# A change to a kernel

A Trainium2 kernel in raw Bass. Each change is traced through the code before it is run; then its result is given, and at the end why.

## The inputs

From the reference program:

~~~python
D_MODEL = 1024
BATCH = 1
SEQ = 256
DEPTH = 1
N_MEM = 256
HEAD_DIM = 64
FOX_HEADS = D_MODEL // HEAD_DIM
FOX_W = FOX_HEADS * HEAD_DIM
SB_HEADS = D_MODEL // HEAD_DIM
SB_W = SB_HEADS * HEAD_DIM
LRU_W = D_MODEL
LRU_BLOCKS = D_MODEL // HEAD_DIM
LRU_BW = LRU_W // LRU_BLOCKS
LRU_CONV = 4
LRU_C = 8.0
MEM_HEADS = 4
MEM_HD = D_MODEL // MEM_HEADS
MEM_W = MEM_HEADS * MEM_HD
N_BRANCH = 4
BRANCH_W = D_MODEL
D_FF = ((8 * D_MODEL // 3 + 255) // 256) * 256
FFN_CONV = 3
Q_BLOCK = 128
EPS = 1e-6
N_IN = 3 * FOX_W + FOX_HEADS + 2 * LRU_W + 3 * SB_W + MEM_W + N_BRANCH * D_MODEL
DEPTH_2 = 2
GRID_W = 64
CTX_LEN = 256
BRANCH_W_2 = 512
NA_HEADS = 8
NA_DH = BRANCH_W_2 // NA_HEADS
NA_WIN_R = 8
NA_WIN_C = 16
DA_HEADS = 4
DA_DH = 64
DA_VD = 2 * DA_DH
DA_QK = DA_HEADS * 2 * DA_DH
GM_GROUPS = 4
GM_CHUNK = 128
GM_GW = BRANCH_W_2 // GM_GROUPS
N_BRANCH_2 = 3
N_EXPERTS = 16
EC_CAPACITY = 2
EXPERT_FF = 1024
ROPE_THETA = 10000.0
ROPE_AXIS = DA_DH // 2
N_MOD = 6
def setup_inputs(seed=0):
    out = dict(first_inputs(seed))
    for name, value in second_inputs(seed + 1).items():
        if name != "x":
            out[name + "_2"] = value
    return out
def setup_inputs(seed=0):
    import zlib
    import numpy as np
    out = dict(_drawn_inputs(seed))
    spreads = {}
    factors = {'attn_norm_g': 5.416,
     'mem_norm_g': 8.0,
     'fox_q_norm_g': 8.0,
     'fox_k_norm_g': 8.0,
     'lru_conv_b': 4.619,
     'lru_b_a': 21.411,
     'lru_b_x': 8.0,
     'mem_q_norm_g': 8.0,
     'mem_k_norm_g': 8.0,
     'b_gate': 8.0,
     'ffn_norm_g': 4.198,
     'ffn_conv_b': 8.0,
     'g_norm1_2': 3.32,
     'g_norm2_2': 4.277,
     'na_rpb_2': 25.742,
     'da_lam_q1_2': 7.172,
     'da_lam_k1_2': 8.0,
     'da_lam_q2_2': 5.335,
     'da_lam_k2_2': 43.196,
     'da_subln_g_2': 25.078,
     'gm_ln_g_2': 5.86,
     'gm_ln_b_2': 8.0,
     'gm_b_s_2': 3.535}
    for name, (base, spread) in spreads.items():
        noise = np.random.default_rng([zlib.crc32(name.encode()), seed]).standard_normal(out[name].shape)
        drawn = base * np.exp(spread * noise) if base else spread * noise
        out[name] = jnp.asarray(drawn.astype(out[name].dtype))
    for name, factor in factors.items():
        out[name] = (out[name] * factor).astype(out[name].dtype)
    return out
~~~

## The kernel

This version passes the check below. Parts that the changes do not touch are left out, as marked.

~~~python
import math
from contextlib import ExitStack
import numpy as np
import concourse.bass as bass
from concourse import mybir
F32 = mybir.dt.float32
F32R = mybir.dt.float32r
ACT = mybir.ActivationFunctionType
ALU = mybir.AluOpType
AX = mybir.AxisListType
P = 128
D = 1024
DC = D // P
T = 256
# ... lines 15 to 19 left out
LAYERS = 2
BW = 512
BC = BW // P
NA_HEADS = BW // HD
EXPERTS = 16
CAP = 2 * T // EXPERTS
MODC = 6 * DC
GRID = 64
# ... lines 28 to 30 left out
R = 6
LOAD_TURN = R * 2 // math.gcd(R, 2)
PIECE = 1024
WORDS = 2 * PIECE
AHEAD = 3
# ... lines 36 to 40 left out
CONSTS = {}
# ... lines 42 to 45 left out
    CONSTS[_name] = (_at, _at + _n)
    _at += _n
N_CONST = _at
# ... lines 49 to 61 left out
    PAR2[_name] = (_at, _at + _n)
    _at += _n
# ... lines 64 to 80 stand in the diff
MERGE_PIECES = 3 * 2 * (TILE + BC * 512) // PIECE + 2 * TILE // PIECE
MIX_PIECES = (8 * TILE + 3 * 2 * (TILE + BC * 512) + 2 * TILE) // PIECE
# ... lines 83 to 89 stand in the diff
def _mark():
    at = 22 * 4
    def steps(part, slots, split):
        nonlocal at
        for slot in slots:
            at += split
            if ada_step(part, slot):
                RAW[at:at + 2] = ADA
                at += 2
                if ada_step(part, slot)[2] == DC - 1:
                    ADA_LAST[ada_step(part, slot)[:2]] = at - 1
    steps(0, range(32), 2)
    at += BLOCK_PIECES - 22 * 4 - 64
    for layer in range(LAYERS):
        at += MIX_PIECES - MERGE_PIECES
        if layer == 0:
            steps(1, range(DC), 0)
        at += MERGE_PIECES
# ... lines 108 to 119 stand in the diff
def _mark_low():
    split = np.array(SPLIT_AT)
    block = 226
    layer = MIX_PIECES
    for lo, hi in ((24, 40), (88, 152), *((block + l * layer + 12, block + l * layer + 32) for l in range(LAYERS)),
                   (block + 32, block + 35)):
        GPS_LOW[split[lo:hi]] = True
_mark_low()
class Cursor:
# ... lines 129 to 134 left out
        self.ring = list(range(NB))
        self.turn = 0
# ... lines 137 to 142 left out
    def base(self, kind):
        return self.rounds.get(kind, 0)
    def add(self, kind, n):
        self.rounds[kind] = self.base(kind) + n
    def piece_use(self, piece, k=0, unit=1, period=4):
        v = unit * (piece // period + k)
        return v if self.i is None else v + self.i * (unit * (self.pieces_per // period))
    def split_use(self, piece, k=0):
        v = int(SPLIT_NO[piece]) // 4 + k
        return v if self.i is None else v + self.i * (self.pieces_per // 4)
    def place(self, g):
# ... lines 154 to 163 left out
        self.ring, self.turn = list(banks), 0
# ... lines 165 to 172 left out
    def bank(self, g=None):
# ... lines 174 to 183 left out
def build(nc, a, out):
    ctx = ExitStack()
    with ctx:
        sb = lambda name, shape: ctx.enter_context(nc.sbuf_tensor(name, shape, F32))
        sem = lambda name: ctx.enter_context(nc.semaphore(name))
        with ExitStack() as place:
            ring = place.enter_context(nc.sbuf_tensor("ring", [P, R, WORDS], F32))
            WK = place.enter_context(nc.sbuf_tensor("WK", [P, WK_WORDS], F32))
            hi_place = place.enter_context(nc.sbuf_tensor("hi_place", [P, 2, WORDS], F32))
            A_place = place.enter_context(nc.sbuf_tensor("A_place", [P, 2, DC, 2 * T], F32))
            const = place.enter_context(nc.sbuf_tensor("const", [P, N_CONST], F32))
        ring_lo = ctx.enter_context(nc.sbuf_tensor("ring_lo", [P, R, WORDS], F32R))
        WKR = ctx.enter_context(nc.sbuf_tensor("WKR", [P, WK_WORDS], F32R))
        piece_hi = ctx.enter_context(nc.sbuf_tensor("piece_hi", [P, 4, PIECE], F32R))
# ... lines 198 to 200 left out
        XT = sb("XT", [P, DC, 2 * T])
# ... lines 202 to 210 left out
        ps = ctx.enter_context(nc.psum_tensor("ps", [P, 8, 512], F32))
        def cst(name):
            lo, hi = CONSTS[name]
# ... lines 214 to 223 left out
        sb_mask = const_r[:, CONSTS["sb_mask"][0]:CONSTS["sb_mask"][1]]
        ROWS = const[:, CONSTS["causal"][0]:CONSTS["causal"][0] + 512]
        def wk(at, *shape):
            n = int(np.prod(shape))
            v = WK[:, at:at + n]
            if len(shape) == 1:
                return v
            names = "abcd"[:len(shape)]
            return v.rearrange(f"p ({' '.join(names)}) -> p {' '.join(names)}",
                               **{x: s for x, s in zip(names[1:], shape[1:])})
        def f32(x):
            return x.bitcast(F32)
        landed = [sem(f"landed{s}") for s in range(R)]
        hi_done = [sem(f"hi_done{j}") for j in range(4)]
        lo_done = [sem(f"lo_done{j}") for j in range(4)]
# ... lines 239 to 245 stand in the diff
        const_load = sem("const_load")
        stored = sem("stored")
# ... lines 248 to 283 left out
        moe_h = sem("moe_h")
        moe_g = sem("moe_g")
# ... lines 286 to 289 left out
        moe_y = sem("moe_y")
# ... lines 291 to 320 left out
        h2_lo = sem("h2_lo")
# ... lines 322 to 337 left out
        def barrier(eng, cur):
# ... lines 339 to 342 left out
            eng.drain().then_inc(stage_done, 1)
            cur.stage += 1
            eng.wait_ge(stage_done, 4 * cur.stage)
        def split_hi(act, cur):
            no, slot, at = int(SPLIT_NO[cur.s]), cur.s // 2 % R, cur.s % 2 * PIECE
            act.wait_ge(landed[slot], cur.piece_use(cur.s, 1, 16, 2 * R))
            if no >= 4:
                old = SPLIT_AT[no - 4]
                assert cur.i is None or old == cur.s - 4
                act.wait_ge(piece_used[old % 4], cur.piece_use(old, 1))
            nc.scalar.activation(piece_hi[:, no % 4, :], ring[:, slot, at:at + PIECE], ACT.Copy).then_inc(hi_done[no % 4], 1)
            cur.s += 1
        def split_lo(eng, cur):
            no, slot, at = int(SPLIT_NO[cur.s]), cur.s // 2 % R, cur.s % 2 * PIECE
            eng.wait_ge(hi_done[no % 4], cur.split_use(cur.s, 1))
            to, of, hi = ring_lo[:, slot, at:at + PIECE], ring[:, slot, at:at + PIECE], f32(piece_hi[:, no % 4, :])
            if cur.who == "dve":
                nc.vector.tensor_tensor(to, of, hi, ALU.subtract).then_inc(lo_done[no % 4], 1)
            else:
                nc.gpsimd.tensor_tensor(to, of, hi, ALU.subtract).then_inc(lo_done[no % 4], 1)
# ... lines 363 to 368 left out
                    cur.s += 1
        def split_ahead(eng, cur):
# ... lines 371 to 377 stand in the diff
                elif cur.who == "dve":
                    if GPS_LOW[cur.s]:
                        cur.s += 1
                    else:
                        split_lo(eng, cur)
                else:
                    return
        def next_piece(eng, cur, n=1):
            for _ in range(n):
                assert RAW[cur.p] == SPLIT
                cur.p += 1
                whole = RAW[cur.p] == ADA and RAW[cur.p + 2] == ADA
                while RAW[cur.p] == ADA:
                    cur.p += 1
                if not whole:
                    split_ahead(eng, cur)
        def raw_piece(pe, cur):
            slot, at = cur.p // 2 % R, cur.p % 2 * PIECE
            assert RAW[cur.p]
# ... lines 397 to 417 stand in the diff
            pe.wait_ge(lo_done[j], cur.split_use(cur.p, 1))
            cur.p += 1
            return piece_hi[:, j, :], ring_lo[:, slot, at:at + PIECE]
        def three(out_, l, r, first, last):
            nc.tensor.matmul(out_, l[0], r[0], start=first, stop=False)
            nc.tensor.matmul(out_, l[0], r[1], start=False, stop=False)
            return nc.tensor.matmul(out_, l[1], r[0], start=False, stop=last)
        def idle_products(pe, n, out_):
            for _ in range(n):
                nc.tensor.matmul(out_, ident, const[:, 0:2 * P], start=True, stop=True)
# ... lines 428 to 432 left out
        def bank_parts(pe, cur, parts, turn=False):
            b = cur.bank()
            if cur.taken_before():
                pe.wait_ge(bank_free[b], cur.bank_use())
            for rows, at, n, pairs in parts:
                for k, (l, r) in enumerate(pairs):
                    if turn:
                        last = nc.tensor.transpose(ps[0:rows, b, at:at + n], l, r)
                    else:
                        last = nc.tensor.matmul(ps[0:rows, b, at:at + n], l, r,
                                                start=(k == 0), stop=(k == len(pairs) - 1))
            last.then_inc(bank_full[b], 1)
            cur.g += 1
        def read_bank(eng, cur, mine, op, piece=False):
            b = cur.bank()
            if mine:
                eng.wait_ge(bank_full[b], cur.bank_use(1))
                if piece:
                    eng.sem_inc(piece_used[cur.p % 4], 1)
# ... lines 452 to 455 left out
        def skip_fm(eng, cur, banks, kc=DC):
            for j in range(banks):
                read_bank(eng, cur, False, None, piece=(kc == DC or j % 2 == 1))
        def fm_banks(pe, cur, moving, n, banks, kc=DC, ready=None):
            for c in range(banks):
# ... lines 461 to 463 left out
                for k in range(kc):
                    block = c * kc + k
                    if block % 8 == 0:
                        hi, lo = piece_of(pe, cur)
# ... lines 468 to 471 left out
                    if block % 8 == 7 and k < kc - 1:
                        last.then_inc(piece_used[(cur.p - 1) % 4], 1)
# ... lines 474 to 477 left out
        def tm_piece(pe, cur, t0, tt, j):
            banks = [cur.bank(cur.g + m) for m in range(tt)]
            hi, lo = piece_of(pe, cur)
# ... lines 481 to 490 left out
            if j < 3:
                last.then_inc(piece_used[(cur.p - 1) % 4], 1)
# ... lines 493 to 497 left out
        def copies(eng, who, cur, dst, banks, n, scale=1.0, func=None, tm=False, first=0, passed=0):
# ... lines 499 to 510 left out
        def split_x_act(act, cur, groups):
            for src_, hi in groups:
                nc.scalar.activation(hi, src_, ACT.Copy).then_inc(x_hi, 1)
            cur.add("x", len(groups))
        def split_x_dve(dve, cur, groups):
            for n, (src_, hi, lo) in enumerate(groups):
                dve.wait_ge(x_hi, cur.base("x") + n + 1)
                nc.vector.tensor_tensor(lo, src_, f32(hi), ALU.subtract).then_inc(x_lo, 1)
# ... lines 519 to 546 left out
        def att_pe(pe, cur, at, also=lambda slot: None, idle_n=(0, 0)):
# ... lines 548 to 551 left out
            def scores(r):
# ... lines 553 to 557 left out
                for qt in range(2):
                    for a in range(2):
                        pairs = at["qk"](r, a, qt)
# ... lines 561 to 564 left out
            def turn(r, j):
# ... lines 566 to 616 left out
        def att_act(act, cur, steps, at, also=lambda slot: None):
# ... lines 618 to 633 left out
            def copy(r, j):
                act.wait_ge(att_turned, CREDIT + cbase + r * len(chunks) + j + 1)
                act.wait_ge(att_y, CREDIT + base + r)
                if nk > T:
                    dst, src = pt_all[:, chunks[j][0], :, :], ps[:, 4:6, :]
                    dst = dst.rearrange("p (b k) q -> p b (k q)", b=2)
                elif len(chunks[j]) == 2:
                    dst, src = pt_all[:, 0:2, 0:2, :].rearrange("p a k q -> p a (k q)"), ps[:, 4:6, :]
                else:
                    dst, src = pt_all[:, 0, 0:2, :].rearrange("p k q -> p (k q)"), ps[:, 4, :]
                nc.scalar.activation(dst, src, ACT.Copy).then_inc(att_copied, 1)
# ... lines 645 to 668 left out
        def att_dve(dve, cur, steps, at, also=lambda slot: None):
# ... lines 670 to 748 left out
        def turn_in_read(eng, who, cur, tiles, col0, behind=None):
# ... lines 750 to 763 left out
        def square_act(act, cur, sq, n, c, *written):
            for g in written:
                act.wait_ge(bank_free[cur.bank(g)], cur.bank_use(1, g))
            nc.scalar.activation(sq[0][:, c, 0:n], XT[:, c, 0:n], ACT.Square).then_inc(sq_done, 1)
# ... lines 768 to 816 left out
        def main_norm_act(act, cur, steps, n, shift=None, split=True, streams=None):
# ... lines 818 to 830 left out
        def norm_product_dve(dve, cur, c, st, gain):
            tok = slice(st * T, (st + 1) * T)
            nc.vector.scalar_tensor_tensor(HF[:, c, tok], XT[:, c, tok], gain(c, st), RB[:, tok], ALU.mult, ALU.mult)                .then_inc(normed, 1)
        def norm_low_dve(dve, cur, c, st, shift):
            tok = slice(st * T, (st + 1) * T)
            dve.wait_ge(x_hi, cur.base("x") + 1)
            if shift:
                nc.vector.scalar_tensor_tensor(AL[:, c, tok], HF[:, c, tok], shift(c, st), f32(AH[:, c, tok]),
                                               ALU.add, ALU.subtract).then_inc(x_lo, 1)
            else:
                nc.vector.tensor_tensor(AL[:, c, tok], HF[:, c, tok], f32(AH[:, c, tok]), ALU.subtract).then_inc(x_lo, 1)
            cur.add("x", 1)
        def main_norm_dve(dve, cur, steps, n, gain, shift=None, split=True, streams=None, between=lambda: None):
# ... lines 844 to 875 left out
        def norm_ready(pe, cur, n, streams=None):
# ... lines 877 to 915 left out
        def head_norm_pe(pe, cur, h, pieces=0, piece=lambda j: None, between=lambda: None, late=None):
# ... lines 917 to 945 left out
        def head_norm_act(act, cur, steps, h, after_squares=lambda: None, ahead=lambda: None, between=lambda: None, late=None):
# ... lines 947 to 959 left out
        def qk_written(eng, cur, behind=0):
            for g in (cur.g - behind - 2, cur.g - behind - 1):
                eng.wait_ge(bank_free[cur.bank(g)], cur.bank_use(1, g))
        def head_norm_dve(dve, cur, steps, h, ahead=lambda: None, between=lambda: None, late=None):
# ... lines 964 to 1003 left out
        def v_pe(pe, cur, kv=0):
# ... lines 1005 to 1017 left out
        def v_read(eng, who, cur, h, passed=0):
# ... lines 1019 to 1057 left out
        def fox_pe(pe, cur, also):
# ... lines 1059 to 1067 left out
            def turn(r):
# ... lines 1069 to 1122 left out
        def fox_dve(dve, cur, steps, also):
            def maxima(r):
# ... lines 1125 to 1128 left out
                nc.vector.tensor_tensor(t, fox_ps(r), CUM[:, 2 * r:2 * r + 2, :], ALU.subtract).then_inc(att_read, 1)
# ... lines 1130 to 1179 left out
        def sb_pe(pe, cur):
# ... lines 1181 to 1190 left out
            def turn(r):
# ... lines 1192 to 1376 left out
        def merge_pe(pe, cur, branches, kc, n, ada=None):
# ... lines 1378 to 1398 left out
        def mix_lo_pool(pool, cur, n, chunks):
            for c in chunks:
                pool.wait_ge(mix_hi, cur.base("mix") + c + 1)
                nc.gpsimd.tensor_tensor(AL[:, c, 0:n], MIXT[:, c, 0:n], f32(AH[:, c, 0:n]), ALU.subtract).then_inc(mix_lo, 1)
# ... lines 1403 to 1426 left out
        def merge_dve(dve, cur, steps, branches, kc, n, y, ada=None):
# ... lines 1428 to 1437 left out
            for i in range(branches):
                dve.wait_ge(y_hi, cur.base("y") + 1 + i)
                nc.vector.tensor_tensor(yl, y[:, i, :, 0:n], f32(yh), ALU.subtract).then_inc(y_lo, 1)
# ... lines 1441 to 1470 left out
        def out_dve(dve, cur, n, gain=None):
# ... lines 1472 to 1490 left out
        def up_loop(eng, cur, tile_, steps=None, per=0):
# ... lines 1492 to 1502 left out
        def up_dve(dve, cur, steps):
# ... lines 1504 to 1506 left out
            def tile_(n):
# ... lines 1508 to 1512 left out
                for j in range(2):
# ... lines 1514 to 1525 left out
                    dve.sem_inc(piece_used[cur.p % 4], 1)
# ... lines 1527 to 1543 left out
        def down_read(eng, cur, read, behind=None):
# ... lines 1545 to 1564 left out
        def ada_pe(pe, cur, merge, slot):
# ... lines 1566 to 1580 left out
            for q in range(4):
                if q % 2 == 0:
                    piece = raw_piece(pe, cur)
# ... lines 1584 to 1590 left out
        def ada_dve(dve, cur, merge, slot):
# ... lines 1592 to 1599 left out
            if ada_step(merge, slot) and ada_step(merge, slot)[2] == DC - 1:
                n = ADA_NO[ada_step(merge, slot)[:2]]
                dve.wait_ge(ada_full, n + 1)
                dve.sem_inc(piece_used[ADA_LAST[ada_step(merge, slot)[:2]] % 4], 1)
# ... lines 1604 to 1628 left out
        def wide_piece_pe(pe, cur, tt, part):
            hi, lo = piece_of(pe, cur)
# ... lines 1631 to 1641 left out
            if part == 0:
                last.then_inc(piece_used[(cur.p - 1) % 4], 1)
# ... lines 1644 to 1792 left out
        def gmlp_mix_act(act, cur, tt):
            skip_banks(cur, tt)
            for m in range(tt):
# ... lines 1796 to 1807 stand in the diff
        AUX = wk(4224, 8)
        AFFW = wk(4352, 2, 64)
        LEFT, TOP, PICK, PLACE = wk(4608, T), wk(4480, 4, 8), wk(4864, T), wk(5120, T)
# ... lines 1811 to 1815 left out
        def route_pe(pe, cur, st, ada):
# ... lines 1817 to 1857 left out
            bank_parts(pe, cur, [(P, m * 64, 64, [(PLACE[0:64, m * P:(m + 1) * P], ident[0:64, 0:64])]) for m in range(2)], turn=True)
# ... lines 1859 to 1862 left out
            pe.wait_ge(onehot, 2 * cur.base("route") + 1)
            for s in range(st):
# ... lines 1865 to 1871 stand in the diff
            cur.add("h2", tt)
            pe.wait_ge(onehot, 2 * cur.base("route") + 2)
            for s in range(st):
                for half in range(2):
                    bank_parts(pe, cur, [(P, g_ * T + m * P, P, [(PH[:, 2 * s + m, (2 * half + g_) * P:(2 * half + g_ + 1) * P], ident)])
                                         for g_ in range(2) for m in range(2)], turn=True)
# ... lines 1878 to 1880 left out
        def route_act(act, cur, steps, st):
            tt = 2 * st
            skip_banks(cur, 1)
            for i, (m, h) in enumerate(row_order(tt)):
# ... lines 1885 to 1891 left out
                if h == 1:
                    act.wait_ge(bank_free[cur.bank(cur.g - 1)], cur.bank_use(1, cur.g - 1))
                    nc.scalar.activation(H2_HI[:, m, :], H2[m], ACT.Copy).then_inc(h2_hi, 1)
# ... lines 1895 to 1897 left out
            for s in range(st):
                for c in range(DC):
                    read_bank(act, cur, c % 2 == 0, lambda bank, s=s, c=c: nc.scalar.activation(
                        XIN[:, c, :, s, :], bank.rearrange("p (e i) -> p e i", e=EXPERTS), ACT.Copy))
            for s in range(st):
                for half in range(2):
                    read_bank(act, cur, True, lambda bank, s=s, half=half: nc.scalar.activation(
                        GT[:, s, 2 * half:2 * half + 2, :], bank.rearrange("p (g t) -> p g t", g=2), ACT.Copy))
            cur.add("route", 1)
        def route_pool(pool, cur, st):
            for m in range(2 * st):
# ... lines 1909 to 1915 stand in the diff
                nc.gpsimd.memset(XIN[:, :, :, 1, :], 0.0).then_inc(no_context, 1)
            cur.add("route", 1)
        def route_dve(dve, cur, steps, st, ada):
# ... lines 1919 to 1945 left out
            row = ps[0:rows, b, 0:T]
            for j in range(CAP // 8):
# ... lines 1948 to 1954 left out
                row = LEFT[0:rows, :]
# ... lines 1956 to 1963 left out
            place = ps[:, cur.bank(), 0:P].rearrange("p (m s e) -> p s m e", m=2, s=2)
# ... lines 1965 to 1972 left out
            dve.sem_inc(bank_free[cur.bank()], 1)
# ... lines 1974 to 1976 left out
            for s in range(st):
                for c in range(DC):
                    read_bank(dve, cur, c % 2 == 1, lambda bank, s=s, c=c: nc.vector.tensor_copy(
                        XIN[:, c, :, s, :], bank.rearrange("p (e i) -> p e i", e=EXPERTS)))
            for b in range(NB):
                dve.wait_ge(bank_full[b], cur.used(b))
            for m in range(tt):
                ins = nc.vector.tensor_tensor(ph[:, m], f32(one_hot[:, m]), AFF[:, m, :].unsqueeze(2).to_broadcast([P, EXPERTS, CAP]),
# ... lines 1985 to 1988 left out
                ada_dve(dve, cur, 1, 24)
            skip_banks(cur, 2 * st)
# ... lines 1991 to 2004 stand in the diff
            pe.wait_ge(moe_saved[1], n - n % 4)
# ... lines 2006 to 2012 stand in the diff
            for j, c in enumerate(chunks):
                dve.wait_ge(moe_back, done + j + 1)
                for s in range(st):
                    tok = slice(s * T, (s + 1) * T)
                    ins = nc.vector.scalar_tensor_tensor(XT[:, c, tok], ps[:, banks[c % 2], tok], MOD[:, layer * MODC + 5 * DC + c, s:s + 1],
                                                         XT[:, c, tok], ALU.mult, ALU.add)
                ins.then_inc(moe_added, 1)
        def experts_pe(pe, cur, st, layer):
            e0 = cur.base("moe")
            assert cur.p == EXPERTS_AT[layer]
            if st == 1:
                pe.wait_ge(no_context, 1)
            for e in range(EXPERTS):
                n = e0 + e
# ... lines 2027 to 2035 left out
                last.then_inc(moe_h, 1)
# ... lines 2037 to 2040 left out
                last.then_inc(moe_g, 1)
# ... lines 2042 to 2054 left out
                last.then_inc(moe_y, 1)
                if e >= 4:
                    add_group_pe(pe, cur, st, e // 4 - 1, range(2 * (e % 4), 2 * (e % 4) + 2), (h1, h3), n)
# ... lines 2058 to 2067 stand in the diff
                    ins = save_expert(e, s, 1, lambda to, of: nc.scalar.activation(to, of, ACT.Copy))
                ins.then_inc(moe_saved[1], 1)
# ... lines 2070 to 2076 stand in the diff
                if e > 0:
                    save(e - 1)
                act.wait_ge(moe_turned, n + 1)
                if n >= 1:
# ... lines 2081 to 2096 stand in the diff
            for e in range(EXPERTS):
                n = e0 + e
# ... lines 2099 to 2106 stand in the diff
                nc.vector.tensor_tensor(HID[:, e % 2, :], SG, ps[:, 2 * (e % 2) + 1, :], ALU.mult).then_inc(moe_hid, 1)
                if e >= 5:
# ... lines 2109 to 2119 stand in the diff
            for c in range(DC):
                def op(bank, c=c):
                    for s in range(st):
                        tok = slice(s * T, (s + 1) * T)
                        ins = nc.vector.scalar_tensor_tensor(XT[:, c, tok], bank[:, tok], MOD[:, layer * MODC + 5 * DC + c, s:s + 1],
                                                             XT[:, c, tok], ALU.mult, ALU.add)
# ... lines 2126 to 2128 left out
        OUT = wk(8192, TT, D)
        def turn_out_pe(pe, cur):
            for m in range(TT):
                for h in range(2):
                    bank_parts(pe, cur, [(P, c * P, P, [(HF[:, 4 * h + c, m * P:(m + 1) * P], ident)])
# ... lines 2134 to 2145 left out
        OUT_DONE = [17, 25]
        @block.sync
        def _(sp):
            def load(t, j):
                sp.dma_start(ring[:, j, :], a["stream"][one(t)].rearrange("a p w -> (a p) w")).then_inc(landed[j], 16)
            sp.dma_start(const[:, 0:P], a["const"][:, 0:P]).then_inc(first_loads, 16)
            sp.dma_start(XIN_TM[:, 0:2, :], a["x"].rearrange("a (m p) d -> p (a m) d", p=P)).then_inc(first_loads, 16)
            sp.dma_start(XIN_TM[:, 2:4, :], a["mem"].rearrange("a (m p) d -> p (a m) d", p=P)).then_inc(first_loads, 16)
            sp.dma_start(const[:, P:], a["const"][:, P:]).then_inc(const_load, 16)
            for j in range(R):
                load(j, j)
            def one_load(t):
                q = 2 * (t - R) + 1
                sp.wait_ge(piece_used[q % 4], q // 4 + 1)
                load(t, t % R)
            def run(t, end):
                turns = (end - t) // LOAD_TURN
                with sp.Fori(0, turns) as i:
                    for j in range(LOAD_TURN):
                        q = 2 * (t + j - R) + 1
                        sp.wait_ge(piece_used[q % 4], i * (LOAD_TURN // 2) + (q // 4 + 1))
# ... lines 2167 to 2181 stand in the diff
            pe.wait_ge(first_loads, 16 * 3)
            turn_in_pe(pe, cur, XIN_TM, range(4))
# ... lines 2184 to 2221 left out
            pe.wait_ge(loads, 16 * LOADS["ctx"])
# ... lines 2223 to 2270 left out
        def _(act):
# ... lines 2272 to 2285 left out
            head_norm_act(act, cur, steps, fox_norm,
                          ahead=lambda: v_read(act, "act", cur, 0), between=lambda: next_piece(act, cur, 2),
# ... lines 2288 to 2471 left out
        def _(pool):
            cur = Cursor("pool")
            steps = Steps(pool, pool_step)
            for signal in looped:
                pool.sem_inc(signal, CREDIT)
# ... lines 2477 to 2495 left out
            pool.dma_start(CTX_TM, a["ctx"].rearrange("a (m p) d -> p (a m) d", p=P)).then_inc(loads, 16)
# ... lines 2497 to 2504 left out
            for layer in range(LAYERS):
# ... lines 2506 to 2524 left out
                mix_lo_pool(pool, cur, n, range(DC))
                squares_pool(pool, cur, steps, SQ_MIX, n)
# ... lines 2527 to 2533 stand in the diff
                    n_loads += 1
# ... lines 2535 to 2541 left out
def _chunks(v):
    return v.reshape(-1, P).T
def _rows(w):
# ... lines 2545 to 2551 stand in the diff
        w = _rows(w)
        for c in range(lo, hi, 512):
            put(w[:, :, c:c + 512])
    def fm(w, lo, hi):
        w = _rows(w)[:, :, lo:hi]
        put(w.reshape(P, w.shape[1], -1, P).transpose(0, 2, 1, 3))
    def wide(w, lo, hi):
        w = _rows(w)
        for c in range(lo, hi, 256):
            for k in range(0, DC, 4):
                put(w[:, k:k + 4, c:c + 256])
# ... lines 2563 to 2589 left out
    for l in range(LAYERS):
        w = x["w_in_2"][l]
        for at, f in ((0, fm), (4, fm), (1, tm), (5, fm), (2, fm), (3, wide), (7, wide), (6, wide)):
# ... lines 2593 to 2596 left out
        for n in range(3):
            for h in range(2):
                lo = 8 * BW + n * D + h * 512
# ... lines 2600 to 2602 left out
        fm(x["w_out_2"][l], 0, D)
        if l == 0:
            for slot in range(DC, 3 * DC):
# ... lines 2606 to 2618 stand in the diff
    for w in parts:
        while w.shape[1]:
# ... lines 2621 to 2627 stand in the diff
    c = {}
    c["ident"] = np.eye(P)
    c["tri"] = (i[:, None] >= i[None, :])
    c["ones"] = np.ones((P, P))
    row = (i[:, None] + P * np.arange(2)[None, :])
    c["causal"] = np.tile(np.where(i[None, :] <= i[:, None], 0.0, NEG), (1, 2))
    strict = np.where(i[None, :] < i[:, None], 0.0, NEG)
    c["sb_mask"] = np.concatenate([np.zeros((P, P)), strict, np.full((P, 1), -NEG), strict, np.zeros((P, 1))], axis=1)
    start = np.zeros((P, 2, SB))
# ... lines 2637 to 2639 left out
    inv = (np.float32(10000.0) ** (-np.arange(0, 32, 2, dtype=np.float32) / np.float32(32))).astype(np.float32)
    place = np.where((f < 32)[:, None], (t // GRID)[None, :], (t % GRID)[None, :]).astype(np.float32)
    ang = place * inv[f % 16][:, None]
    c["cos"], c["sin"] = np.cos(ang), np.sin(ang)
    swap = np.zeros((P, P))
    for p in range(P):
        first = p % 32 < 16
# ... lines 2647 to 2653 left out
    const = np.zeros((P, N_CONST), np.float32)
    for name, (lo, hi) in CONSTS.items():
# ... lines 2656 to 2659 left out
    for name, (lo, hi) in table.items():
# ... lines 2661 to 2663 left out
def _layout(x):
    const = _constants()
# ... lines 2666 to 2688 left out
    na = np.full((LAYERS, P, 8, 2, T), NEG, np.float32)
    for l in range(LAYERS):
        par2.append(_params(PAR2, dict(
            g1=_chunks(x["g_norm1_2"][l]), g2=_chunks(x["g_norm2_2"][l]),
            subln=x["da_subln_g_2"][l].reshape(P, 1), b_s=x["gm_b_s_2"][l].T,
            lam_q=np.stack([x["da_lam_q1_2"][l], x["da_lam_q2_2"][l]], axis=1),
            lam_k=np.stack([x["da_lam_k1_2"][l], x["da_lam_k2_2"][l]], axis=1),
# ... lines 2696 to 2704 stand in the diff
        "ln_g": x["gm_ln_g_2"], "ln_b": x["gm_ln_b_2"],
    }
def kernel(**inputs):
# ... lines 2708 to 2711 left out
    for name, v in _layout({k: np.asarray(v) for k, v in inputs.items()}).items():
        v = np.ascontiguousarray(v)
        arrays[f"in_{name}"] = v
        aps[name] = nc.dram_tensor(f"in_{name}", v.shape, mybir.dt.from_np(v.dtype), kind="ExternalInput").ap()
    aps["cum_scratch"] = nc.dram_tensor("cum_scratch", (HEADS, T), F32).ap()
    out = nc.dram_tensor("out_0", (1, T, D), F32, kind="ExternalOutput").ap()
# ... lines 2718 to 2720 left out
~~~

## The check

Each version is built for the chip and then run in the instruction-level simulator with its race detector on. The run must end, and the outputs must be finite and agree with the reference within bounds. A version can fail by a data race, a semaphore race, a deadlock, NaN or inf, wrong values, a read of memory that it has not written, or a refusal by the build. The simulator fills memory that was never written with NaN and refuses most reads of bytes that still belong to an earlier tile.

## Change 1, to the kernel above

~~~diff
--- before.py
+++ after.py
@@ -64,17 +64,15 @@
 N_PAR2 = _at
 N_PAR = max(N_PAR1, N_PAR2)
 TILE = DC * 512
-AHEAD_OF = [[(e, 8) for e in (2, 3, 4, 5)], [(e, 8) for e in (2, 3, 4, 5, 6, 7, 8)]]
-AHEAD_NO = [len(x) for x in AHEAD_OF]
-AHEAD_PLACES = max(AHEAD_NO)
 STREAM_WORDS = (6 + 4 + 6 + 6 + 16 + 2 + FC // 2) * TILE + FC * D \
-    + LAYERS * ((12 + 8) * TILE + 3 * 2 * (TILE + BC * 512) + (2 + 6 * EXPERTS) * TILE) \
-    - sum(AHEAD_NO) * WORDS
+    + LAYERS * ((12 + 8) * TILE + 3 * 2 * (TILE + BC * 512) + 2 * TILE)
 N_SLOTS = STREAM_WORDS // WORDS
 assert STREAM_WORDS % WORDS == 0
-SPLIT, EXPERT, ADA = 0, 1, 2
+SPLIT, PAST, ADA = 0, 1, 2
 EXPERT_PIECES = 6 * TILE // PIECE
-EXPERTS_PIECES = [EXPERTS * EXPERT_PIECES - 2 * n for n in AHEAD_NO]
+BLOCK = 4 * PIECE
+EXPERT_BLOCKS = EXPERT_PIECES // 4
+BLOCKS = EXPERTS * EXPERT_BLOCKS
 EXPERTS_AT = []
 PIECES = STREAM_WORDS // PIECE
 BLOCK_PIECES = ((6 + 4 + 6 + 6 + 16 + 2 + FC // 2) * TILE + FC * D) // PIECE
@@ -83,7 +81,7 @@
 ADA_GROUPS = {0: ((0, 0), (0, 1), (0, 2)), 1: ((1, 0), (1, 1), (1, 2))}
 ADA_NO = {group: n for n, group in enumerate(ADA_GROUPS[0] + ADA_GROUPS[1])}
 RAW = np.zeros(PIECES + 64, int)
-RAW[PIECES:] = EXPERT
+RAW[PIECES:] = PAST
 ADA_LAST = {}
 def ada_step(part, slot):
     return (*ADA_GROUPS[part][slot // DC], slot % DC) if slot < DC * len(ADA_GROUPS[part]) else None
@@ -108,12 +106,27 @@
         if layer == 0:
             steps(1, range(DC, 3 * DC), 0)
         EXPERTS_AT.append(at)
-        RAW[at:at + EXPERTS_PIECES[layer]] = EXPERT
-        at += EXPERTS_PIECES[layer]
     assert at == PIECES
-def expert_at(layer, e, i):
-    return EXPERT_PIECES * e + i - 2 * sum(x < (e, i) for x in AHEAD_OF[layer])
 _mark()
+def _block_places(layer):
+    oldest = EXPERTS_AT[layer] // 2 % R
+    pairs = [f"ring{((oldest + 1) // 2 + j) % 3}" for j in range(3)]
+    if layer == 0:
+        once, turn = ["hi", "far", *pairs, "near"], ["hi", "far", *pairs]
+    else:
+        once, turn = [*pairs, "hi", "far", "near", "a1", "spare"], [*pairs, "hi", "far", "a1"]
+    return once + [turn[i % len(turn)] for i in range(BLOCKS - len(once))]
+BLOCK_AT = [_block_places(layer) for layer in range(LAYERS)]
+BLOCK_NAMES = ("hi", "far", "near", "a1", "spare", "ring0", "ring1", "ring2")
+def halved(layer, b):
+    return b == BLOCKS - 1 or BLOCK_AT[layer][b] == "spare"
+def transfers_into(layer, b):
+    name = BLOCK_AT[layer][b]
+    return sum((l, i) < (layer, b) and BLOCK_AT[l][i] == name for l in range(layer + 1) for i in range(BLOCKS))
+def halved_ahead_of(layer, b):
+    return sum((l, i) < (layer, b) and halved(l, i) for l in range(layer + 1) for i in range(BLOCKS))
+def held_by(layer, b):
+    return max((i for i in range(b) if BLOCK_AT[layer][i] == BLOCK_AT[layer][b]), default=None)
 SPLIT_AT = [p for p in range(PIECES) if RAW[p] == SPLIT]
 SPLIT_NO = np.concatenate([[0], np.cumsum(RAW == SPLIT)])
 GPS_LOW = np.zeros(PIECES + 64, bool)
@@ -239,7 +252,9 @@
         piece_used = [sem(f"piece_used{j}") for j in range(4)]
         bank_full = [sem(f"bank_full{b}") for b in range(NB)]
         bank_free = [sem(f"bank_free{b}") for b in range(NB)]
-        ahead_landed = [sem(f"ahead_landed{j}") for j in range(AHEAD_PLACES)]
+        block_landed = {name: sem(f"block_landed_{name}") for name in BLOCK_NAMES}
+        second_half_landed = sem("second_half_landed")
+        block_used = sem("block_used")
         stage_done = sem("stage_done")
         loads = sem("loads")
         first_loads = sem("first_loads")
@@ -371,7 +386,7 @@
             while True:
                 while RAW[cur.s] and cur.s < PIECES:
                     cur.s += 1
-                if cur.s >= PIECES or SPLIT_NO[cur.s] >= SPLIT_NO[cur.p] + AHEAD or cur.s > cur.p + 2 * R - 2:
+                if cur.s >= [*EXPERTS_AT, PIECES][cur.base("moe") // EXPERTS] or SPLIT_NO[cur.s] >= SPLIT_NO[cur.p] + AHEAD or cur.s > cur.p + 2 * R - 2:
                     return
                 if cur.who == "act":
                     split_hi(eng, cur)
@@ -397,21 +412,31 @@
             pe.wait_ge(landed[slot], 16 * (cur.p // (2 * R) + 1))
             cur.p += 1
             return ring[:, slot, at:at + PIECE]
-        def ahead_place(j):
-            if j in (2, 3):
-                return hi_place[:, j - 2, :]
-            if j in (5, 6):
-                return A_place[:, j - 5, DC // 2:, :].rearrange("p k t -> p (k t)")
-            return wk({0: 10240, 1: 14336, 4: 12288}[j], WORDS)
-        def ahead_piece(pe, layer, j, i):
-            at = i % 2 * PIECE
-            pe.wait_ge(ahead_landed[j], 16 * sum(n > j for n in AHEAD_NO[:layer + 1]))
-            return ahead_place(j)[:, at:at + PIECE]
+        def block_place(name):
+            if name == "hi":
+                return hi_place[:, :, :].rearrange("p a w -> p (a w)")
+            if name == "a1":
+                return A_place[:, 1].rearrange("p k t -> p (k t)")
+            if name in ("near", "far"):
+                return wk({"near": 8192, "far": 12288}[name], BLOCK)
+            slot = 2 * int(name[4])
+            return ring[:, slot:slot + 2, :].rearrange("p a w -> p (a w)")
+        spare_const = const[:, CONSTS["swap"][0]:CONSTS["swap"][0] + WORDS]
+        spare_context = XT[:, :, T:2 * T]
+        def block_half(pe, layer, b, q, n):
+            name = BLOCK_AT[layer][b]
+            if n == 0 and q == 0:
+                pe.wait_ge(block_landed[name], 16 * (transfers_into(layer, b) + 1))
+            if n == 0 and q == 2 and halved(layer, b):
+                pe.wait_ge(second_half_landed, 16 * (halved_ahead_of(layer, b) + 1))
+            if name == "spare" and q < 2:
+                at = 2 * (2 * q + n)
+                return spare_context[:, at:at + 2, :]
+            place = spare_const if name == "spare" else block_place(name)
+            at = (q - 2 if name == "spare" else q) * PIECE + n * 512
+            return place[:, at:at + 512].rearrange("p (a t) -> p a t", a=2)
         def raw_used(ins, cur):
             ins.then_inc(piece_used[(cur.p - 1) % 4], 1)
-        def past_raw(eng, cur, n):
-            cur.p += n
-            split_ahead(eng, cur)
         def piece_of(pe, cur):
             assert RAW[cur.p] == SPLIT
             j, slot, at = int(SPLIT_NO[cur.p]) % 4, cur.p // 2 % R, cur.p % 2 * PIECE
@@ -1796,12 +1821,14 @@
                 read_bank(act, cur, True, lambda bank, m=m: nc.scalar.activation(
                     Y2[:, 2, :, m * P:(m + 1) * P], bank.rearrange("p (c t) -> p c t", c=BC), ACT.Copy))
         XIN = wk(0, DC, EXPERTS, 2, CAP)
-        YE = wk(8192, 2, 4, D)
-        H2 = [YE[:, m // 2, m % 2, :] for m in range(4)]
+        YE = wk(8192, 2, 2, D)
+        H2 = [wk(8192 + m * D, D) for m in range(4)]
         GT = wk(16384, 2, 4, T)
         PH = wk(18432, 4, EXPERTS * CAP)
         AFF = small[:, 0:64].rearrange("p (m e) -> p m e", m=4)
         H2_HI, H2_LO = (A[:, j].rearrange("p k t -> p (k t)").rearrange("p (m d) -> p m d", m=4) for j in range(2))
+        def h2_low(st):
+            return H2_LO if st == 2 else H2_HI[:, 2:4]
         ONE = WKR[:, 18432:18432 + 4 * EXPERTS * CAP].rearrange("p (m e) -> p m e", m=4)
         HID, SG = wk(18432, 2, 512), wk(18432 + 1024, 512)
         HIDT = wk(18432 + 1536, 4, P)
@@ -1865,7 +1892,7 @@
                 pe.wait_ge(h2_lo, cur.base("h2") + 2 * s + 2)
                 for c in range(DC):
                     bank_parts(pe, cur, [(P, 0, 512, [(part[:, 2 * s + m, c * P:(c + 1) * P], ONE[:, 2 * s + m, :])
-                                                      for m in range(2) for part in (H2_HI, H2_LO)])])
+                                                      for m in range(2) for part in (H2_HI, h2_low(st))])])
                     at = DC * s + c
                     if ada and at % 2 == 1 and at < 12:
                         ada_pe(pe, cur, 1, 18 + at // 2)
@@ -1909,7 +1936,7 @@
                 pool.wait_ge(h2_hi, cur.base("h2") + m + 1)
                 if m == 2:
                     pool.wait_ge(placed, cur.base("route") + 1)
-                nc.gpsimd.tensor_tensor(H2_LO[:, m, :], H2[m], f32(H2_HI[:, m, :]), ALU.subtract).then_inc(h2_lo, 1)
+                nc.gpsimd.tensor_tensor(h2_low(st)[:, m, :], H2[m], f32(H2_HI[:, m, :]), ALU.subtract).then_inc(h2_lo, 1)
             cur.add("h2", 2 * st)
             if st == 1:
                 pool.wait_ge(onehot, 2 * cur.base("route") + 1)
@@ -1991,14 +2018,12 @@
             cur.add("route", 1)
         ROWS_E = 2 * CAP
         def halves_pe(pe, cur, layer, e, part, lhs, bank, k):
-            i = DC * part + k
-            ahead = (e, i - i % 2) in AHEAD_OF[layer]
-            piece = ahead_piece(pe, layer, AHEAD_OF[layer].index((e, i - i % 2)), i) if ahead else raw_piece(pe, cur)
+            b = EXPERT_BLOCKS * e + (DC * part + k) // 4
             for n in range(2):
-                last = nc.tensor.matmul(ps[64 * n:64 * n + 64, bank, :], lhs, piece[:, n * 512:n * 512 + 512],
-                                        start=(k == 0), stop=(k == DC - 1))
-            if k < DC - 1 and not ahead:
-                raw_used(last, cur)
+                last = nc.tensor.matmul(ps[64 * n:64 * n + 64, bank, :].rearrange("p (a t) -> p a t", a=2), lhs,
+                                        block_half(pe, layer, b, k % 4, n), start=(k == 0), stop=(k == DC - 1))
+            if k == 3:
+                last.then_inc(block_used, 1)
             return last
         def add_group_pe(pe, cur, st, g, chunks, banks, n):
             pe.wait_ge(moe_saved[0], n - n % 4)
@@ -2006,7 +2031,7 @@
             for c in chunks:
                 b = banks[c % 2]
                 for s in range(st):
-                    last = nc.tensor.matmul(ps[:, b, s * T:(s + 1) * T], YE[:, s, g, c * P:(c + 1) * P], GT[:, s, g, :],
+                    last = nc.tensor.matmul(ps[:, b, s * T:(s + 1) * T], YE[:, s, g % 2, c * P:(c + 1) * P], GT[:, s, g, :],
                                             start=True, stop=True)
                 last.then_inc(moe_back, 1)
         def add_group_dve(dve, st, layer, g, chunks, banks, done):
@@ -2058,10 +2083,10 @@
             cur.add("moe", EXPERTS)
         def save_expert(e, s, half, copy):
             row = CAP * (e % 4)
-            return copy(YE[row:row + CAP, s, e // 4, half * 512:half * 512 + 512],
+            return copy(YE[row:row + CAP, s, e // 4 % 2, half * 512:half * 512 + 512],
                         ps[64 * half + CAP * s:64 * half + CAP * (s + 1), 6 + e % 2, :])
         def experts_act(act, cur, st, layer):
-            e0, p0 = cur.base("moe"), cur.p
+            e0 = cur.base("moe")
             def save(e):
                 act.wait_ge(moe_y, e0 + e + 1)
                 for s in range(st):
@@ -2070,7 +2095,6 @@
             for e in range(EXPERTS):
                 n = e0 + e
                 act.wait_ge(moe_h, n + 1)
-                act.sem_inc(piece_used[(p0 + expert_at(layer, e, 7)) % 4], 1)
                 if n >= 1:
                     act.wait_ge(moe_hid, n)
                 nc.scalar.activation(SG, ps[:, 2 * (e % 2), :], ACT.Silu).then_inc(moe_silu, 1)
@@ -2081,16 +2105,15 @@
                     act.wait_ge(moe_y, n)
                 nc.scalar.activation(HIDT, ps[:, 4 + e % 2, :].rearrange("p (c s) -> p c s", c=4), ACT.Copy).then_inc(moe_copied, 1)
             save(EXPERTS - 1)
-            past_raw(act, cur, EXPERTS_PIECES[layer])
             cur.add("moe", EXPERTS)
+            split_ahead(act, cur)
         def experts_dve(dve, cur, st, layer):
-            e0, p0 = cur.base("moe"), cur.p
+            e0 = cur.base("moe")
             def add(e):
                 h = 2 * (e % 2)
                 add_group_dve(dve, st, layer, e // 4 - 1, range(2 * (e % 4), 2 * (e % 4) + 2), (h, h + 1), cur.base("back") + 2 * (e - 4))
             def save(e):
                 dve.wait_ge(moe_y, e0 + e + 1)
-                dve.sem_inc(piece_used[(p0 + expert_at(layer, e, 23)) % 4], 1)
                 for s in range(st):
                     ins = save_expert(e, s, 0, nc.vector.tensor_copy)
                 ins.then_inc(moe_saved[0], 1)
@@ -2099,8 +2122,6 @@
                 if e > 0:
                     save(e - 1)
                 dve.wait_ge(moe_g, n + 1)
-                if (e, 14) not in AHEAD_OF[layer]:
-                    dve.sem_inc(piece_used[(p0 + expert_at(layer, e, 15)) % 4], 1)
                 dve.wait_ge(moe_silu, n + 1)
                 if n >= 2:
                     dve.wait_ge(moe_turned, n - 1)
@@ -2109,11 +2130,11 @@
                     add(e - 1)
             save(EXPERTS - 1)
             add(EXPERTS - 1)
-            past_raw(dve, cur, EXPERTS_PIECES[layer])
             cur.add("moe", EXPERTS)
+            split_ahead(dve, cur)
         def scatter_pe(pe, cur, st):
             for c in range(DC):
-                bank_parts(pe, cur, [(P, s * T, T, [(YE[:, s, 3, c * P:(c + 1) * P], GT[:, s, 3, :])])
+                bank_parts(pe, cur, [(P, s * T, T, [(YE[:, s, 1, c * P:(c + 1) * P], GT[:, s, 3, :])])
                                      for s in range(st)])
             cur.add("back", 24)
         def scatter_dve(dve, cur, st, layer):
@@ -2167,15 +2188,52 @@
                         load(i * LOAD_TURN + (t + j), (t + j) % R)
                 for u in range(t + turns * LOAD_TURN, end):
                     one_load(u)
-            def come_ahead(layer):
-                sp.wait_ge(stage_done, 4 * OUT_DONE[layer])
-                for j in range(AHEAD_NO[layer]):
-                    sp.dma_start(ahead_place(j), a["ahead"][layer, j]).then_inc(ahead_landed[j], 16)
+            def wait_block_used(layer, b):
+                done = EXPERTS * layer + b // EXPERT_BLOCKS
+                part = b % EXPERT_BLOCKS // 2
+                if b % 2 == 0:
+                    sp.wait_ge(block_used, 3 * done + part + 1)
+                else:
+                    sp.wait_ge((moe_h, moe_g, moe_y)[part], done + 1)
+            def wait_ring_used(layer, name):
+                for slot in (2 * int(name[4]), 2 * int(name[4]) + 1):
+                    held = EXPERTS_AT[layer] // 2 - 1
+                    held -= (held - slot) % R
+                    q = 2 * held + 1
+                    sp.wait_ge(piece_used[q % 4], q // 4 + 1)
+            def load_block(layer, b):
+                name = BLOCK_AT[layer][b]
+                words = a["blocks"][layer, b]
+                if name == "spare":
+                    sp.dma_start(spare_context, words[:, 0:WORDS].rearrange("p (k t) -> p k t", k=DC)).then_inc(block_landed[name], 16)
+                    sp.dma_start(spare_const, words[:, WORDS:BLOCK]).then_inc(second_half_landed, 16)
+                elif halved(layer, b):
+                    sp.dma_start(block_place(name)[:, 0:WORDS], words[:, 0:WORDS]).then_inc(block_landed[name], 16)
+                    sp.dma_start(block_place(name)[:, WORDS:BLOCK], words[:, WORDS:BLOCK]).then_inc(second_half_landed, 16)
+                else:
+                    sp.dma_start(block_place(name), words).then_inc(block_landed[name], 16)
+            def blocks(layer):
+                first = [0, 1, 5, 2, 3, 4] if layer == 0 else [0, 1, 2, 3, 4, 6, 7, 5]
+                for b in first:
+                    name = BLOCK_AT[layer][b]
+                    if name == "hi":
+                        sp.wait_ge(stage_done, 4 * OUT_DONE[layer])
+                    if name == "near":
+                        sp.wait_ge(h2_lo, (4, 6)[layer])
+                    if name[:4] == "ring":
+                        wait_ring_used(layer, name)
+                    load_block(layer, b)
+                for b in range(len(first), BLOCKS):
+                    wait_block_used(layer, held_by(layer, b))
+                    load_block(layer, b)
             run(R, EXPERTS_AT[0] // 2)
-            come_ahead(0)
-            run(EXPERTS_AT[0] // 2, EXPERTS_AT[1] // 2 + 4)
-            come_ahead(1)
-            run(EXPERTS_AT[1] // 2 + 4, N_SLOTS)
+            blocks(0)
+            for t in range(EXPERTS_AT[0] // 2, EXPERTS_AT[0] // 2 + R):
+                name = f"ring{t % R // 2}"
+                wait_block_used(0, max(b for b in range(BLOCKS) if BLOCK_AT[0][b] == name))
+                one_load(t)
+            run(EXPERTS_AT[0] // 2 + R, EXPERTS_AT[1] // 2)
+            blocks(1)
         @block.tensor
         def _(pe):
             cur = Cursor("pe")
@@ -2527,7 +2585,6 @@
                 barrier(pool, cur)
                 route_pool(pool, cur, n // T)
                 barrier(pool, cur)
-                cur.p += EXPERTS_PIECES[layer]
                 n_loads += 4
                 if layer < LAYERS - 1:
                     pool.dma_start(par[:, 0:N_PAR2], a["par2"][layer + 1]).then_inc(loads, 16)
@@ -2545,7 +2602,7 @@
     return w.reshape(-1, P, w.shape[1]).transpose(1, 0, 2)
 def _stream(x):
     parts = []
-    ahead = np.zeros((LAYERS, AHEAD_PLACES, P, WORDS), np.float32)
+    blocks = np.zeros((LAYERS, BLOCKS, P, BLOCK), np.float32)
     def put(w):
         parts.append(w.reshape(P, -1))
     def tm(w, lo, hi):
@@ -2606,13 +2663,9 @@
                 ada(1, slot)
         for e in range(EXPERTS):
             for i, name in enumerate(("w_e1_2", "w_e3_2", "w_e2_2")):
-                w = _rows(x[name][l, e]).reshape(P, -1)
-                for t in range(w.shape[1] // WORDS):
-                    words = w[:, WORDS * t:WORDS * (t + 1)]
-                    if (e, DC * i + 2 * t) in AHEAD_OF[l]:
-                        ahead[l, AHEAD_OF[l].index((e, DC * i + 2 * t))] = words
-                    else:
-                        put(words)
+                w = _rows(x[name][l, e]).reshape(P, 2, BLOCK)
+                for h in range(2):
+                    blocks[l, EXPERT_BLOCKS * e + 2 * i + h] = w[:, h]
     assert sum(w.shape[1] for w in parts) == STREAM_WORDS, (sum(w.shape[1] for w in parts), STREAM_WORDS)
     stream = np.zeros((N_SLOTS, P, WORDS), np.float32)
     at = 0
@@ -2621,7 +2674,7 @@
             n = min(WORDS - at % WORDS, w.shape[1])
             stream[at // WORDS, :, at % WORDS:at % WORDS + n] = w[:, :n]
             at, w = at + n, w[:, n:]
-    return stream, ahead
+    return stream, blocks
 def _constants():
     i = np.arange(P)
     t = np.arange(T)
@@ -2696,9 +2749,9 @@
             w_router=_rows(np.pad(x["w_router_2"][l], ((0, 0), (0, 16)))), g_final=_chunks(x["g_final_2"])), N_PAR2))
         b = np.where(inside[None], x["na_rpb_2"][l][:, dr, dc], np.float32(NEG))
         na[l] = b.reshape(8, 2, P, T).transpose(2, 0, 1, 3)
-    stream, ahead = _stream(x)
+    stream, blocks = _stream(x)
     return {
-        "stream": stream, "ahead": ahead, "x": x["x"], "mem": x["mem"], "ctx": x["ctx_2"], "const": const,
+        "stream": stream, "blocks": blocks, "x": x["x"], "mem": x["mem"], "ctx": x["ctx_2"], "const": const,
         "ada_par": np.concatenate([_chunks(b) for b in x["b_ada_2"]] + [both.reshape(P, 2 * DC)], axis=1),
         "par1": _params(PAR1, par1, N_PAR1), "par2": np.stack(par2), "lru_w": lru_w,
         "na_bias": na.reshape(LAYERS, P, -1), "w_s": np.ascontiguousarray(x["gm_w_s_2"].transpose(0, 3, 1, 2)),
~~~

### Trace

1. The hunks in order:
   - Constants: the `AHEAD_*` tables go; `BLOCK` = 4096 words, `EXPERT_BLOCKS` = 6 and `BLOCKS` = 96 arrive; expert words leave the stream.
   - `_mark`: no expert pieces. New `_block_places`, `halved`, `transfers_into`, `halved_ahead_of`, `held_by`.
   - Semaphores: `ahead_landed` becomes `block_landed[name]`, `second_half_landed`, `block_used`.
   - `split_ahead`: new limit taken from `EXPERTS_AT`.
   - `block_place`/`block_half`: blocks in ring pairs, `hi_place`, `A_place[:, 1]`, WK 8192 and 12288, the XT context half and `const` from `swap`.
   - `YE` shrinks to two groups, `H2` is packed, `h2_low(st)` is added.
   - Expert loops: piece increments are removed, `g % 2` is used, `split_ahead` comes after `cur.add`.
   - Sync queue: `blocks(layer)`. Pool: no piece skip. Host: `blocks` array.

2. Stream totals. The first part is 51·4096 + 22·1024 words, or 226 pieces. Each layer adds (20·4096 + 6·6144 + 2·4096)/1024 = 124, so `PIECES` = 474 and `N_SLOTS` = 237. In `_mark` the first part ends at 226 + 48 = 274. Layer 0 adds 76 + 48, giving 398; layer 1 adds 76, giving 474. `assert at == PIECES` holds, and `EXPERTS_AT` = [398, 474], both even.

3. Block order. Layer 0 has `oldest` = 199 % 6 = 1, so the pairs are ring1, ring2, ring0. Blocks 0 to 5 sit in hi, far, ring1, ring2, ring0, near, and block 6 returns to hi. Layer 1 has `oldest` = 3, so the pairs are ring2, ring0, ring1, then hi, far, near, a1, spare, and block 8 returns to ring2. Host and reader agree: `w[:, h]` is stored at 6e + 2i + h, and `halves_pe` reads 6e + (8·part + k)//4 with `q` = k % 4.

4. Is a ring pair overwritten while stream pieces are still read? For layer 0 ring1, slot 2, `held` = 198 − (196 % 6) = 194, q = 389, and the wait is `piece_used[1]` ≥ 98; piece 389 is the 98th of its class. Slot 0 holds 198, the last ADA piece 397, with wait ≥ 100, raised by `dve.sem_inc(piece_used[ADA_LAST[...] % 4], 1)`. For layer 1 ring1, slot 2 holds 236, q = 473, wait ≥ 119. Each wait names the last piece in its slot.

5. Can those waits jam the sync queue? `run(R, 199)` has already loaded every slot that routing consumes. The near load waits `h2_lo` ≥ 4, raised by Pool, which needs PE's row transposes but no block. Routing therefore completes without later sync work, and SP then finishes blocks 2, 3 and 4.

6. Reuse waits. `block_used` rises at k = 3 of each part, three per expert. Even block b waits 3·done + part + 1; odd b waits `moe_h`, `moe_g` or `moe_y` at done + 1.
   - First trip: block 6 waits on block 0, `block_used` ≥ 1.
   - Middle: block 50 is turn index 44, 44 % 5 = 4, so ring0, held by 45. 45//6 = 7 and 45 % 6 = 3, so `moe_g` ≥ 8.
   - Last: block 95 is index 89, ring0, held by 90; `block_used` ≥ 46 in layer 0.

   Each holder has a smaller index than its successor, so PE needs nothing that SP loads later. The Trainium skill's TensorE page says matmuls start and complete in program order, so an increment on a part's last matmul covers all its reads.

7. Landing counts. A place is refilled only after its use, so its semaphore has one transfer in flight. `second_half_landed` is expected at 16, 32 and 48 for layer 0 block 95, the spare, and layer 1 block 95; each wait precedes any later transfer on it. That meets the DMA page's rule that only the full 16 means landed.

8. YE against near. YE and near are both WK 8192 to 12288. Near carries block 5 only, the second half of expert 0's w2. The first YE write is `save(0)`, after `moe_y` and so after that read. Does YE group 2 then overwrite group 0 too early? Group 0 is multiplied in PE iterations 4 to 7, while `save(8)` waits `moe_y` of expert 8, which PE completes after iteration 7's additions. Group 3 is read at index 1 by `scatter_pe`, matching 12//4 % 2.

9. H2 against near and far. H2[2:4] moves to 10240 to 12288. Formerly an ahead transfer filled that range from the same barrier, so no other route buffer can lie there. Near is loaded only after `h2_lo` reaches 4 or 6, hence after Pool read H2 and, through `h2_hi`, after ACT did. Far is 12288 to 16384; its upper half was an ahead place in layer 0 and its lower half one in layer 1. A layer 0 temporary in the lower half other than the old H2[2:4] would matter; the route norm's buffers are left out.

10. a1 in layer 1. `A_place[:, 1]` is filled from `OUT_DONE` on, so H2's low part must leave it. With st = 1, `h2_low` is `H2_HI[:, 2:4]`, written by Pool for m = 0, 1 and read by PE at 2·0 + m. ACT writes only `H2_HI[:, 0:2]`. That second half formerly took an ahead transfer, so it is free. Layer 0 keeps H2_LO and has no a1.

11. The spare block, layer 1 block 7. `XT[:, :, 256:512]` takes 8·256 words; q = 0, 1 and n = 0, 1 read rows 0, 2, 4, 6, two each. With st = 1 the printed uses stay in tokens 0 to 255 (`square_act` to n, additions with s = 0). The second half fills 2048 words from `swap`. Whether routing or the final turn reads a constant there, or `idle_products` with `const[:, 0:2 * P]` does, depends on the CONSTS order, which is left out.

12. Return to the stream. After experts, ACT splits piece 398, waiting `landed[1]` ≥ 16·(398//12 + 1) = 544; slot 199 is load 199//6 + 1 = 34 of ring slot 1. SP issues it after ring0's last block is used. `piece_hi` aliases `hi_place`; `save(15)` has waited the final `moe_y`, so no expert product still reads it. The `split_ahead` limit is 398 before `moe` is added and 474 after. Slots 199 to 204 load singly and `run(205, 237)` continues with matching counts. Pool's removed skip agrees with the shorter stream.

13. Operands. Output `[64, 2, 256]` meets right-hand side `[128, 2, 256]`, 512 columns in one bank, all F32. DMA touches only SBUF and DRAM. Block transfers span 128 partitions with long runs, far below the descriptor limit.

14. Weighing: no printed line breaks an order or a count. The riskiest new access is the spare's constant half, whose layout is unseen; for near and YE the closing lines are `act.wait_ge(moe_y, e0 + e + 1)` and `dve.wait_ge(moe_y, e0 + e + 1)`. The forecast is a pass, with remaining doubt on a race or overwritten constant.

Verdict before the run: it passes the check (chance of passing: 77 in 100).

### Result

The version passed the check. It also gave the right result on a Trainium2 chip.

## Why change 1 passed

A near version failed with a semaphore race:

~~~text
SemaphoreRace: PE (I-11531) waits for semaphore $139 block_landed_ring0 >= 304, which can be met by SP (I-322) (incremented it to 304) and also by SP (I-323) (incremented it to 320): on hardware the wait may pass after either.
~~~

From that version to this one:

~~~diff
--- before.py
+++ after.py
@@ -123,6 +123,7 @@
 def transfers_into(layer, b):
     name = BLOCK_AT[layer][b]
-    return sum(1 + halved(l, i) for l in range(layer + 1) for i in range(BLOCKS)
-               if (l, i) < (layer, b) and BLOCK_AT[l][i] == name)
+    return sum((l, i) < (layer, b) and BLOCK_AT[l][i] == name for l in range(layer + 1) for i in range(BLOCKS))
+def halved_ahead_of(layer, b):
+    return sum((l, i) < (layer, b) and halved(l, i) for l in range(layer + 1) for i in range(BLOCKS))
 def held_by(layer, b):
     return max((i for i in range(b) if BLOCK_AT[layer][i] == BLOCK_AT[layer][b]), default=None)
@@ -253,4 +254,5 @@
         bank_free = [sem(f"bank_free{b}") for b in range(NB)]
         block_landed = {name: sem(f"block_landed_{name}") for name in BLOCK_NAMES}
+        second_half_landed = sem("second_half_landed")
         block_used = sem("block_used")
         stage_done = sem("stage_done")
@@ -424,6 +426,8 @@
         def block_half(pe, layer, b, q, n):
             name = BLOCK_AT[layer][b]
-            if n == 0 and (q == 0 or q == 2 and halved(layer, b)):
-                pe.wait_ge(block_landed[name], 16 * (transfers_into(layer, b) + 1 + q // 2))
+            if n == 0 and q == 0:
+                pe.wait_ge(block_landed[name], 16 * (transfers_into(layer, b) + 1))
+            if n == 0 and q == 2 and halved(layer, b):
+                pe.wait_ge(second_half_landed, 16 * (halved_ahead_of(layer, b) + 1))
             if name == "spare" and q < 2:
                 at = 2 * (2 * q + n)
@@ -2203,8 +2207,8 @@
                 if name == "spare":
                     sp.dma_start(spare_context, words[:, 0:WORDS].rearrange("p (k t) -> p k t", k=DC)).then_inc(block_landed[name], 16)
-                    sp.dma_start(spare_const, words[:, WORDS:BLOCK]).then_inc(block_landed[name], 16)
+                    sp.dma_start(spare_const, words[:, WORDS:BLOCK]).then_inc(second_half_landed, 16)
                 elif halved(layer, b):
                     sp.dma_start(block_place(name)[:, 0:WORDS], words[:, 0:WORDS]).then_inc(block_landed[name], 16)
-                    sp.dma_start(block_place(name)[:, WORDS:BLOCK], words[:, WORDS:BLOCK]).then_inc(block_landed[name], 16)
+                    sp.dma_start(block_place(name)[:, WORDS:BLOCK], words[:, WORDS:BLOCK]).then_inc(second_half_landed, 16)
                 else:
                     sp.dma_start(block_place(name), words).then_inc(block_landed[name], 16)
~~~

The easiest place to break is a block fetched as two transfers: block 95 of each layer, and layer 1's block 7 in "spare". Both halves can be in flight while PE waits only for the first.

The near version counted both halves on `block_landed[name]`. In layer 0, ring0 holds block 4 and then 10, 15, … 95, which is 19 blocks. Block 95 therefore has 18 transfers ahead of it, and PE's first-half wait is 16 · 19 = 304. The second half takes the same semaphore to 320. Those are the two values in the message, so I-322 and I-323 are likely the two halves of that block.

The rule comes from the DMA page: two DMAs in flight need separate semaphores when a wait counts only the first, because early engine completions of the second can fill the count of the first. The message flags the same ambiguity.

Here the second half does `.then_inc(second_half_landed, 16)`, and PE waits `16 * (halved_ahead_of(layer, b) + 1)`, which is 16, 32 and 48 for the three halved blocks. `transfers_into` counts one per block. Within a layer, whole blocks are safe because `wait_block_used(layer, held_by(layer, b))` holds a refill until PE has passed the old block's wait. The spare's separate wait belongs to the same repair; the message does not name it.

The trace in hindsight. The forecast was right. Step 7 decided it: one transfer in flight per place semaphore, and 16, 32, 48 on `second_half_landed`. Step 6 supplies the refill order behind that. The printed counts recompute: 398 and 474, `piece_used[1]` at 98, 100 and 119, `moe_g` ≥ 8, `block_used` ≥ 46, and 544 for the return to the stream.

Steps 9 and 11 left doubts on unprinted lines: a layer 0 temporary in the lower half of far, and the constants that follow `swap`. The simulator pass settles both for that run; the correct chip run showed no harm from either.

To carry over. When one block's load is split into two DMAs that can be in flight together and are waited for separately, check that each half's wait has a semaphore of its own, and that each later transfer on it is issued only after the earlier wait has passed or after the transfers it counts have landed.
